# A change to a kernel

A Trainium2 kernel in raw Bass. Each change is traced through the code before it is run; then its result is given, and at the end why.

## The inputs

From the reference program:

~~~python
D_MODEL = 1024
BATCH = 1
SEQ = 512
DEPTH = 1
DEC_BATCH = 1
DEC_SEQ = 64
PAST_LEN = 512
CHUNK = 64
HEAD_DIM = 64
A_HEADS = 8
A_KV_HEADS = 2
A_GROUP = A_HEADS // A_KV_HEADS
WINDOW = 128
WIN_CHUNKS = WINDOW // CHUNK
B_HEADS = 4
D_FF = 2816
ROPE_THETA = 10000.0
RMS_EPS = 1e-6
Q_BLOCK = 128
A_Q_COLS = A_HEADS * HEAD_DIM
A_KV_COLS = A_KV_HEADS * HEAD_DIM
B_QK_COLS = 2 * B_HEADS * HEAD_DIM
B_V_COLS = B_HEADS * 2 * HEAD_DIM
IN_COLS = A_Q_COLS + 2 * A_KV_COLS + 2 * B_QK_COLS + B_V_COLS
MIX_WIDTH = A_Q_COLS + B_V_COLS
SCALE = HEAD_DIM ** -0.5
NEG = -1e30
kernel_name = "hybrid_swa_sink_diff_attn_macaron_step"
~~~

The reference program's inputs, by name, type and shape:

~~~text
x_prompt: float32 [1, 512, 1024]
x_sample: float32 [1, 64, 1024]
cache_a_k: float32 [1, 1, 128, 2, 64]
cache_a_v: float32 [1, 1, 128, 2, 64]
cache_b_k: float32 [1, 1, 512, 8, 64]
cache_b_v: float32 [1, 1, 512, 4, 128]
ffn1_norm: float32 [1, 1024]
ffn1_w_gate: float32 [1, 1024, 2816]
ffn1_w_up: float32 [1, 1024, 2816]
ffn1_w_down: float32 [1, 2816, 1024]
mix_norm: float32 [1, 1024]
w_in: float32 [1, 1024, 2304]
attn_sinks: float32 [1, 8]
lambda_q1: float32 [1, 64]
lambda_k1: float32 [1, 64]
lambda_q2: float32 [1, 64]
lambda_k2: float32 [1, 64]
subln_norm: float32 [1, 128]
w_out: float32 [1, 1024, 1024]
ffn2_norm: float32 [1, 1024]
ffn2_w_gate: float32 [1, 1024, 2816]
ffn2_w_up: float32 [1, 1024, 2816]
ffn2_w_down: float32 [1, 2816, 1024]
final_norm: float32 [1024]
~~~

## The kernel

This version passes the check below. Parts that the changes do not touch are left out, as marked.

~~~python
import concourse.bass as bass
import numpy as np
from concourse import mybir
from contextlib import ExitStack
FP32 = mybir.dt.float32
FP32R = mybir.dt.float32r
ALU = mybir.AluOpType
ACT = mybir.ActivationFunctionType
AX = mybir.AxisListType
P = 128
D_MODEL, D_FF = 1024, 2816
SEQ, DEC = 512, 64
TOK = SEQ + DEC
HALF = TOK // 2
# ... lines 15 to 18 left out
KF = D_FF // P
PLAIN = 5
PAIRED = 8
TAIL_FROM = 2 * PAIRED
TAIL = KF - TAIL_FROM
KH = KD // 2
# ... lines 25 to 31 left out
RAW_SLOTS, BIG_SLOTS = 3, 2
RAW_SMALL, RAW_BIG = 1280, 1536
RAW_WIDTH = 4608
PART = KH * P
PARTS = 7
H_TILES = PAIRED // 2 * PARTS // 2
# ... lines 38 to 57 left out
PERIODS = [("st", f) for f in range(PLAIN, PAIRED + 1)] + [("sd", 0, e) for e in range(KH)]
PERIODS += [("st", f) for f in range(PAIRED + 1, TAIL_FROM + 1)] + [("sd", 1, e) for e in range(KH)]
PERIODS += [("st", f) for f in range(TAIL_FROM + 1, KF)] + [("sd", 2, e) for e in range(KH - 1)]
N_PERIODS = len(PERIODS)
PERIOD_AT = {k: p for p, k in enumerate(PERIODS)}
BRIDGE = PERIOD_AT[("sd", 2, 0)]
SDS = sum(k[0] == "sd" for k in PERIODS)
ORDER = [KD - 2] + list(range(KD - 2)) + [KD - 1]
FINISHED = {BRIDGE: (0,), BRIDGE + 1: (1, 2), BRIDGE + 2: (3, 4)}
DOWN_SPLIT = 4
LATE = 2048
def k_tiles(p):
    return TAIL // 2 if p >= BRIDGE else KH
def period_key(ffn, p):
    return (PERIODS[p][0], ffn, *PERIODS[p][1:])
FIRST_TILES = 2
FIRST_BLOCKS = [("qk", b) for b in range(FIRST_TILES)] + [("v", c) for c in range(V_BLOCKS)]
def make_counts():
    loads, groups, units, split_after, landing, room = {}, {}, {}, [], {}, {}
    at = [0, 0, 0]
    run, landed = [None, 0, []], [0] * (RAW_SLOTS + BIG_SLOTS)
    def place(key, n_groups, n_units):
        kind = {"st": "big", "sd": "big", "dn": "dn"}.get(key[0], "small")
        if kind == "dn":
            room[key] = split_after[loads[("dn", key[1], KD - 2) if key[2] == KD - 1 else ("st", key[1], PLAIN)]]
        else:
# ... lines 84 to 86 left out
            slot = len(run[2]) % n_slots + (RAW_SLOTS if kind == "big" else 0)
            former = run[2][-n_slots] if len(run[2]) >= n_slots else run[1]
            landed[slot] += 16
            landing[key] = slot, landed[slot]
            if key == ("qk", 0):
                former = loads[("sd", 0, 2, KH - 3)]
# ... lines 93 to 99 left out
    for ffn in range(2):
# ... lines 101 to 103 left out
        for p in range(N_PERIODS):
# ... lines 105 to 108 left out
            place(period_key(ffn, p), 4, PARTS)
# ... lines 110 to 120 left out
LOAD, GROUP, UNIT, LANDING, ROOM = make_counts()
FFN1_UNITS = UNIT[("qk", 0)]
def raw_at(key):
    slot = LANDING[key][0]
    return RAW_SMALL * slot if slot < RAW_SLOTS else RAW_BIG * (slot - RAW_SLOTS)
H_EVENTS = [("B", 1), ("A", 1), ("A", 3), ("B", 3)]
H_EVENTS += [(e, f) for f in range(PLAIN, KF - 1, 2) for e in "BA"]
H_EVENTS += [("E", KF - 2), ("B", KF - 1), ("A", KF - 1)]
def h_count(ffn, e, f):
    return len(H_EVENTS) * ffn + H_EVENTS.index((e, f)) + 1
B11, B21, B22, Q5, Q7, Q6, Q4 = 4, 5, 6, 0, 1, 2, 3
def pair_slot(f, slot):
    if f < TAIL_FROM:
        return PARTS * (f % PAIRED // 2) + slot
    return (PARTS + 1) * ((f - TAIL_FROM) // 2) + slot + (slot >= B21)
# ... lines 136 to 141 left out
    kind = key[0]
    if kind == "gu":
        return (SPLIT_LAST, SPLIT_Z, SPLIT_X)[(2 * key[2] + key[3]) % 3]
    if kind in ("oa", "ob") or kind == "qk" and key[1] >= FIRST_TILES:
        return (SPLIT_X, SPLIT_Y, SPLIT_Z)[(GENERIC.index(key) - THREE_FROM) % 3]
    return (SPLIT_X, SPLIT_Y)[key[-1] % 2]
def split_free(key):
    kind = key[0]
    if kind == "gu":
        _, ffn, f, part = key
# ... lines 152 to 158 left out
    if kind == "qk" and key[1] < FIRST_TILES:
        return UNIT[("sd", 0, 2, KH - 2)] + (2, PARTS)[key[1]]
# ... lines 161 to 175 left out
def make_schedule():
    units, rounds = [], []
    for t in range(PAIRS):
        units += [("A", t, 0), ("A", t, 1), ("As", t, 0)]
    for h in range(B_HEADS):
        units += [("Bs", h, 0)] + [("B", h, i) for i in range(SEQ_TILES)] + [("L", h, 0)]
    events, done = [], [0]
    def step():
        heads = sum(e[0] == "L" for e in events)
        pairs = sum(e[0] == "O" and rounds[e[1]] in ends_a for e in events)
        if done[0] >= min(len(FILLERS) - 1, OB_FROM + heads):
            return False
        if done[0] >= OA_FROM and pairs < 2 * PAIRS:
            return False
        events.append(("k", *FILLERS[done[0]]))
        done[0] += 1
# ... lines 192 to 195 left out
    def score(n):
        kind, t, _ = units[n]
        last = TILES.index(f"qa{t}" if kind[0] == "A" else f"qb{t}")
        while done[0] < (last + 1) * KD + LEAD and step():
            pass
        events.append(("S", n))
    scored = [n for n, u in enumerate(units) if u[0] != "L"]
    ends_a = [(n, 1 if i == 1 else 0) for n, (kind, _, i) in enumerate(units) if (kind, i) == ("A", 1) or kind == "As"]
# ... lines 204 to 209 left out
    for at, n in enumerate(scored):
        kind, head, i = units[n]
        parts = 2 if kind == "A" else 1
# ... lines 213 to 230 left out
        if kind == "B" and i == SEQ_TILES - 1:
# ... lines 232 to 281 left out
def leaves_after(n, part):
    kind, _, i = UNITS[n]
    return kind[1:] == "s" or (kind == "A" and i == 1 and part == 1) or (kind == "B" and i == SEQ_TILES - 1)
def hybrid_step(nc, a, o):
    stack = ExitStack()
    with stack:
# ... lines 288 to 293 left out
        w_hi = sb("w_hi", [P, PARTS * PART], FP32R)
        w_lo = sb("w_lo", [P, PARTS * PART], FP32R)
# ... lines 296 to 302 left out
        with ExitStack() as ffn_mem:
            c_hi = sb("c_hi", [P, KH, PARTS, HALF], FP32R, ffn_mem)
            c_lo = sb("c_lo", [P, KH, PARTS, HALF], FP32R, ffn_mem)
            h_hi = sb("h_hi", [P, H_TILES, TOK], FP32R, ffn_mem)
# ... lines 307 to 310 left out
        pair_hi, pair_lo = (h.rearrange("p s (t n) -> p (s t) n", t=2) for h in (h_hi, h_lo))
        snaps = comb[:, 1]
        snap_g = snaps[:, 0:4, :].rearrange("p (b t) n -> p b t n", b=2)
        snap_u = snaps[:, 4:6, :]
        comb_flat = comb[:, 0].rearrange("p c n -> p (c n)")
        w_sum = comb_flat[:, 0:2 * PART].rearrange("p (s n) -> p s n", s=2)
        loaded_sums = (raw[:, RAW_WIDTH - 2 * PART:RAW_WIDTH], comb_flat[:, 2 * PART:4 * PART])
        late = c_lo[:].rearrange("p j c n -> p (j c n)")
        late_hi, late_lo = (late[:, LATE + n * TAIL * P:LATE + (n + 1) * TAIL * P] for n in range(2))
        down_raw = (raw[:, BIG_SLOTS * RAW_BIG:BIG_SLOTS * RAW_BIG + DOWN_SPLIT * P],
                    comb_flat[:, 4 * PART:4 * PART + (TAIL - DOWN_SPLIT) * P])
        with ExitStack() as att_mem:
# ... lines 323 to 346 left out
            st = am("st", [P, 2, 8, 4])
# ... lines 348 to 356 left out
        acc = stack.enter_context(nc.psum_tensor("acc", [P, 8, BANK], FP32))
# ... lines 358 to 376 left out
        c_ready = sem("c_ready")
# ... lines 378 to 383 left out
        q_ready = sem("q_ready")
# ... lines 385 to 399 left out
        hhi_ready = sem("hhi_ready")
        h_ready = sem("h_ready")
# ... lines 402 to 448 left out
        A_BANK, B_BANK, C_BANK = (0, 4), (1, 5), (2, 6)
        PRODUCTS = ((A_BANK, 0, B11), (C_BANK, 3, Q5), (A_BANK, 4, Q6), (B_BANK, 1, B21), (A_BANK, 5, Q7),
                    (C_BANK, 2, B22), (A_BANK, 6, Q4))
        P1, P5, P6, P2, P7, P3, P4 = range(PARTS)
        def period_weights(ffn, p):
            kind, *at = PERIODS[p]
            if kind == "st":
# ... lines 456 to 459 left out
        def width(p):
            return k_tiles(p) * P
        def slots_of(t):
            return t[:].rearrange("p (s n) -> p s n", s=PARTS)
# ... lines 464 to 471 left out
        def down_halves(d):
            return (w_hi, w_lo) if d == KD - 2 else (late_hi, late_lo)
        def down_cols(t, d, part):
            first, last = ((0, DOWN_SPLIT), (DOWN_SPLIT, TAIL))[part]
            if d == KD - 2:
                return slots_of(t)[:, first:last, PART - P:PART]
            return t[:, first * P:last * P].rearrange("p (s n) -> p s n", n=P)
        def down_k(d, k):
            return k * PART + PART - P if d == KD - 2 else k * P
        def down_src(part):
            return down_raw[part].rearrange("p (s n) -> p s n", n=P)
        def side_of(p):
            return (p + 1) % 2
# ... lines 485 to 489 left out
        def wait_up_free(engine, ffn, f):
            if f % 2:
                engine.wait_ge(h_ready, h_count(ffn, "B", f))
            else:
                engine.wait_ge(h_full, KF * ffn + f + 1)
        def part_cols(n):
            return slice(n * PART, (n + 1) * PART)
        def tile_bank(b):
            return T_BANK if b == 1 else 0
        def tile_users(b):
            name = TILES[b]
            return [n for n, u in enumerate(UNITS) if u[0] != "L" and (
                name == "ka" and u[0][0] == "A" or name == f"qa{u[1]}" and u[0][0] == "A"
                or name[1] == "b" and int(name[2]) == u[1] and u[0][0] == "B")]
# ... lines 504 to 506 left out
        order_at = {n: i for i, n in enumerate(bank_order)}
        score_at = {n: i for i, n in enumerate(score_order)}
        probs_count = {n: i + 1 + sum(UNITS[x][0] == "A" for x in score_order[:i + 1]) for i, n in enumerate(score_order)}
        leaves = [ROUNDS[e[1]][0] for e in EVENTS if e[0] == "O" and leaves_after(*ROUNDS[e[1]])]
        pieces = [n for e, n in ((e[0], ROUNDS[e[1]][0] if e[0] == "O" else e[1]) for e in EVENTS
                                 if e[0] == "L" or e[0] == "O" and leaves_after(*ROUNDS[e[1]]))
                  if e == "L" or UNITS[n][0][0] == "A"]
        mix_count = {n: i + 1 for i, n in enumerate(pieces)}
        copy_count = {n: i + 1 for i, n in enumerate(n for n in leaves if UNITS[n][0][0] == "B")}
        def wait_outputs_left(pe, n):
            if UNITS[n][0][0] == "A":
# ... lines 518 to 533 left out
        def _(sp):
# ... lines 535 to 540 left out
            def load_parts(ffn, p):
                slot = LANDING[period_key(ffn, p)][0] - RAW_SLOTS
                n = width(p)
                sp.dma_start(loaded_sums[slot][:, 0:2 * n], period_weights(ffn, p)[:, 3 * n:5 * n]).then_inc(parts_in[slot], 16)
# ... lines 545 to 549 left out
            def load_ffn(ffn):
# ... lines 551 to 558 left out
                for p in range(N_PERIODS):
# ... lines 560 to 564 left out
                    if p == 1:
                        sp.wait_ge(c_ready, KH * (ffn + 1))
# ... lines 567 to 615 left out
                if i == 2:
                    sp.wait_ge(rope_done, len(TILES))
                    h = B_HEADS - 1
                    sp.dma_start(o["bk_p"][h], k_b[:, h % 2, :]).then_inc(k_stored[h], 16)
                    sp.dma_start(o["bk_s"], k_all_b[:, :, PAST:PAST + DEC]).then_inc(bs_stored, 16)
            load_ffn(1)
            for t in range(2):
                tok = slice(t * HALF, (t + 1) * HALF)
                for d in range(Y_GP, KD, 2):
                    sp.wait_ge(y_ready, (KD - Y_GP) * t + d - Y_GP + 2)
                    sp.dma_start(o["y"][:, d:d + 2, tok], res[:, d:d + 2, tok]).then_inc(y_stored, 16)
                    if d == KD - 4:
                        sp.wait_ge(y_gp, Y_GP * (t + 1))
                        sp.dma_start(o["y"][:, 0:Y_GP, tok], res[:, 0:Y_GP, tok]).then_inc(y_stored, 16)
            sp.wait_ge(y_stored, 16 * 2 * (1 + (KD - Y_GP) // 2))
            sp.wait_ge(kv_stored, KV_STORES)
            sp.wait_ge(bs_stored, 16)
            for h in range(B_HEADS):
                sp.wait_ge(k_stored[h], 16)
        @block.tensor
        def _(pe):
            def block_ready(key):
                pe.wait_ge(split_ready, GROUP[key] + 1)
            def feature_products(bank, base, k_in_block, hi, lo, k, first, last, token_halves=(0, 1)):
                col = base + k_in_block * P
                for n, (w_part, x_part) in enumerate(((w_hi, hi), (w_hi, lo), (w_lo, hi))):
                    for t in token_halves:
                        m = nc.tensor.matmul(acc[:, bank + t, 0:HALF], w_part[:, col:col + P],
                                             x_part[:, k, t * HALF:(t + 1) * HALF],
                                             start=first and n == 0, stop=last and n == 2)
                return m
            def token_sums(norm, bank):
                pe.wait_ge(ssq_added, KD * (norm + 1))
                for tt in range(TOK_TILES):
                    n_tok = P if tt < SEQ_TILES else DEC
                    m = nc.tensor.matmul(acc[0:n_tok, bank, tt:tt + 1], ssq[:, tt * P:tt * P + n_tok], ones[:, 0:1],
                                         start=True, stop=True)
                m.then_inc(sum_done, 1)
            def spread_roots(norm, bank):
                pe.wait_ge(diag_ready, norm + 1)
                for t in range(2):
                    m = nc.tensor.matmul(acc[:, bank + t, 0:HALF], ones[:], sq[:, t * HALF:(t + 1) * HALF],
                                         start=True, stop=True)
                m.then_inc(spread, 1)
            def gate_up_block(ffn, f, part, steps=range(KD)):
                key = ("gu", ffn, f, part)
                bank = 4 * (f % 2) + 2 * part
                if steps[0] == 0:
                    block_ready(key)
                    if f >= 2:
                        pe.wait_ge((g_out, u_out)[part], KF * ffn + f - 1)
                    elif ffn and f == 0:
                        pe.wait_ge(res_ready, DOWNS + KD - 3 + part)
                    elif f == 1 and part == 1:
                        pe.wait_ge(r_ready, NORMS_BEFORE[ffn] + 1)
                for k in steps:
                    if f == 0 and part == 0:
                        pe.wait_ge(u_ready, norms_u(2 * ffn) + k + 1)
                    if f == 0 and (part, k) == (1, KD - 2 + (ffn == 0)):
                        token_sums(2 * ffn, NORM_BANK)
                    if f == 1 and part == 0 and k == SPREAD_AT:
                        spread_roots(2 * ffn, NORM_BANK)
                    m = feature_products(bank, split_base(key), k, h_hi, h_lo, X_AT + k, k == 0, k == KD - 1)
                    if f == PLAIN - 1 and part == 1 and k == 0:
                        m.then_inc(x0_free, 1)
                if steps[-1] == KD - 1:
                    m.then_inc(block_used, 1)
            def wait_period_banks(ffn, p, n):
                if n not in (P1, P5, P2):
                    return
                if p < 2:
                    pe.wait_ge(u_out, KF * ffn + PLAIN + p - 1)
                    return
                former = PERIODS[p - 2]
                if former[0] == "st":
                    if n == P1:
                        pe.wait_ge(c21_out, st_count(ffn, former[1]) + 1)
                    else:
# ... lines 694 to 728 stand in the diff
                hi, lo = down_halves(d)
                for n, (w_part, x_part) in enumerate(((hi, pair_hi), (hi, pair_lo), (lo, pair_hi))):
                    for t in token_halves:
                        at = pair_slot(f, B21) + t if f % 2 else pair_slot(f, B11) + t
                        m = nc.tensor.matmul(acc[:, DOWN_BANK[t], 0:HALF], w_part[:, col:col + P], x_part[:, at, :],
                                             start=k == 0 and n == 0, stop=k == TAIL - 1 and n == 2)
                return m
            def wait_down(ffn, d, k):
                key = ("dn", ffn, d)
                if k in (0, DOWN_SPLIT):
                    pe.wait_ge(split_ready, GROUP[key] + 1 + (k > 0))
                if d == KD - 2:
                    pe.wait_ge(h_ready, h_count(ffn, *(("A", KF - 5), ("A", KF - 5), ("A", KF - 3), ("A", KF - 3),
                                                       ("E", KF - 2), ("B", KF - 1))[k]))
                elif k == 0:
                    pe.wait_ge(res_ready, DOWNS_BEFORE[ffn] + 1)
            def down_block(ffn, d):
                for k in range(TAIL):
                    wait_down(ffn, d, k)
                    m = down_products(ffn, d, k)
                m.then_inc(block_used, 1)
            def ffn(ffn_no):
                for f in range(PLAIN):
                    for steps in (range(KD - 2), range(KD - 2, KD)) if ffn_no and f == 0 else (range(KD),):
                        gate_up_block(ffn_no, f, 0, steps)
                        gate_up_block(ffn_no, f, 1, steps)
                for p in range(N_PERIODS):
                    if p == BRIDGE:
                        down_block(ffn_no, KD - 2)
                    period_products(ffn_no, p)
            def last_down_block():
                for t in range(2):
                    for k in range(TAIL):
                        if t == 0:
                            wait_down(1, KD - 1, k)
                        elif k == TAIL - 2:
                            final_sums(0)
                        m = down_products(1, KD - 1, k, (t,))
                    m.then_inc(last_half, 1)
                final_spread(0)
                final_sums(1)
                final_spread(1)
            def wait_sds(ffn_no):
                pe.wait_ge(d_first, SDS * (ffn_no + 1))
                pe.wait_ge(d_second, SDS * (ffn_no + 1))
            def final_sums(t):
                if t == 0:
                    wait_sds(1)
                    pe.wait_ge(ssq_added, KD * 4 - 1)
                pe.wait_ge(last_sq, t + 1)
                for tt in range(HALF_TILES):
                    n_tok = min(P, HALF - tt * P)
                    tok = slice(t * HALF + tt * P, t * HALF + tt * P + n_tok)
                    nc.tensor.matmul(acc[0:n_tok, FINAL_BANK + t, tt:tt + 1], ssq[:, tok], ones[:, 0:1],
                                     start=True, stop=False)
                    m = nc.tensor.matmul(acc[0:n_tok, FINAL_BANK + t, tt:tt + 1], sq[:, tok], ones[:, 0:1],
                                         start=False, stop=True)
                m.then_inc(sum_done, 1)
            def final_spread(t):
                pe.wait_ge(diag_ready, 4 + t)
                for bank in (COPY_BANK, SPREAD_BANK):
                    m = nc.tensor.matmul(acc[:, bank + t, 0:HALF], ones[:], sq[:, t * HALF:(t + 1) * HALF],
                                         start=True, stop=True)
                    m.then_inc(spread, 1)
            pe.wait_ge(set_up, 1)
            for _ in range(WARM_UP):
                nc.tensor.matmul(acc[:, NORM_BANK, 0:P], ones[:], ones[:], start=True, stop=True)
            ffn(0)
            down_block(0, KD - 1)
            def tile_step(b, k):
                if k == 0:
                    block_ready(("qk", b))
                    if b == 1:
                        pe.wait_ge(res_ready, DOWNS)
                    elif b == 2:
                        pe.wait_ge(v_out, TOK_TILES + V_BANK.index(0) + 1)
                    elif b > 2:
                        pe.wait_ge(x_out, b)
# ... lines 807 to 821 left out
            for c in range(2):
                for kc in range(2):
                    key = ("v", 2 * c + kc)
                    block_ready(key)
                    for tt in range(TOK_TILES):
# ... lines 827 to 834 left out
                        for k in range(V_K):
                            kg = V_K * kc + k
                            tok = slice(tt * P, tt * P + n_tok)
                            for n, (x_part, w_part) in enumerate(((u_hi, w_hi), (u_hi, w_lo), (u_lo, w_hi))):
                                m = nc.tensor.matmul(
                                    acc[0:n_tok, V_BANK[tt], 0:V_HALF], x_part[:, kg, tok],
                                    w_part[:, split_base(key) + k * V_HALF:split_base(key) + (k + 1) * V_HALF],
# ... lines 842 to 845 left out
            def scores(n):
                kind, t, i = UNITS[n]
                bank = pair(n)
                names = ("ka", f"qa{t}") if kind[0] == "A" else (f"kb{t}", f"qb{t}")
# ... lines 850 to 855 left out
                if kind == "A":
# ... lines 857 to 868 left out
                elif kind == "B":
# ... lines 870 to 878 left out
            def transposes(r):
                n, part = ROUNDS[r]
                kind, t, i = UNITS[n]
                pe.wait_ge(probs_ready, probs_count[n] - (1 if kind == "A" and part == 0 else 0))
# ... lines 883 to 887 left out
                if kind == "A":
# ... lines 889 to 894 left out
                elif kind == "B":
# ... lines 896 to 903 left out
            def values(r):
# ... lines 905 to 910 left out
                if kind == "A":
# ... lines 912 to 926 left out
                elif kind == "B":
# ... lines 928 to 962 left out
            def ob_step(d, k):
# ... lines 964 to 982 left out
                col = split_base(("ob", d // 2)) + ((d % 2) * KH - KH) * P
                m = feature_products(bank, col, KH + k, mix_hi, mix_lo, KH + k, k == 0, k == KH - 1)
# ... lines 985 to 1009 left out
        def _(act):
# ... lines 1011 to 1015 left out
            def hi_block(key):
                base, width = split_base(key), block_width(key)
                hi_cols(w_hi[:, base:base + width], raw[:, raw_at(key):raw_at(key) + width], key, split_free(key))
            def former_used(ffn, p, n):
                if p == 0:
                    return UNIT[("gu", ffn, PLAIN - 1, int(n not in (P2, P7)))] + 1
                return UNIT[period_key(ffn, p - 1)] + n + 1
            def hi_loaded_sums(ffn, p):
                slot, count = LANDING[period_key(ffn, p)]
                act.wait_ge(raw_sum[slot - RAW_SLOTS], count)
                act.wait_ge(block_used, former_used(ffn, p, P7))
                nc.scalar.activation(parts_of(w_hi, P5, P7 - P5, p), loaded_of(ffn, p), ACT.Copy).then_inc(hi_ready, 1)
            def hi_sums(ffn, p):
                act.wait_ge(sum_ready, 2 * (N_PERIODS * ffn + p) + 2)
                act.wait_ge(block_used, former_used(ffn, p, P3))
                nc.scalar.activation(parts_of(w_hi, P6, P3 - P6, p), w_sum[:, :, 0:width(p)], ACT.Copy).then_inc(hi_ready, 1)
            def hi_a1(ffn, p):
                hi_cols(parts_of(w_hi, P1, P2 - P1, p), raw_of(ffn, p)[:, 1:3, :], period_key(ffn, p),
                        former_used(ffn, p, P2))
            def hi_a22(ffn, p):
                hi_cols(slots_of(w_hi)[:, P4, 0:width(p)], raw_of(ffn, p)[:, 0, :], period_key(ffn, p),
                        former_used(ffn, p, P4))
            def hi_down(ffn, d, part):
                act.wait_ge(down_in, 32 * (2 * ffn + d - (KD - 2) + 1))
                act.wait_ge(block_used, UNIT[("st", ffn, KF - 1)] + ((DOWN_SPLIT, TAIL)[part] if d == KD - 2 else PARTS))
# ... lines 1041 to 1073 left out
            def pair_hi_b(ffn_no, f):
# ... lines 1075 to 1077 left out
                elif f in (PAIRED + 1, 2 * PAIRED + 1):
                    act.wait_ge(block_used, UNIT[("sd", ffn_no, f // PAIRED - 1, KH - 1)] + PARTS)
                at = pair_slot(f, B21)
                nc.scalar.activation(pair_hi[:, at:at + 2, :], side[:, 6:8, :], ACT.Copy).then_inc(hhi_ready, 1)
            def pair_hi_a(ffn_no, f):
                act.wait_ge(q_ready, KF // 2 * ffn_no + f // 2 + 1)
                at, n = pair_slot(f, Q5), a_parts(f)
                nc.scalar.activation(pair_hi[:, at:at + n, :], side[:, 0:n, :], ACT.Copy).then_inc(hhi_ready, 1)
            def pair_hi_e(ffn_no, f):
                act.wait_ge(h_full, KF * ffn_no + f + 1)
                at = pair_slot(f, B11)
                nc.scalar.activation(pair_hi[:, at:at + 2, :], side[:, 4:6, :], ACT.Copy).then_inc(hhi_ready, 1)
            def comb_hi(ffn_no, j):
                act.wait_ge(comb_ready, KH * ffn_no + j + 1)
                b = comb[:, j % 2]
                nc.scalar.activation(c_hi[:, j, 0, :], b[:, 0, :], ACT.Copy)
                nc.scalar.activation(c_hi[:, j, 1:PARTS, :], b[:, 2:PARTS + 1, :], ACT.Copy).then_inc(chi_ready, 1)
# ... lines 1095 to 1111 left out
                        comb_hi(ffn_no, f)
                    if f and f + 2 < PLAIN:
                        hi_block(("gu", ffn_no, f + 2, 0))
                    if f == 1:
                        pair_hi_b(ffn_no, f)
                    if f % 2:
                        pair_hi_a(ffn_no, f)
                else:
                    hi_a1(ffn_no, 0)
                    hi_loaded_sums(ffn_no, 0)
                    silu(ffn_no, f)
                    pair_hi_b(ffn_no, f - 1)
            def snap(to, ffn_no, p, n):
                key = period_key(ffn_no, p)
                wait_snap_free(ffn_no, p, n)
                act.wait_ge(block_used, UNIT[key] + n + 1)
                scale = (1.0 if key[0] == "st" else 0.5) * (-1.0 if n in (P5, P7) else 1.0)
                nc.scalar.activation(to, acc[:, PRODUCTS[n][0][side_of(p)], 0:HALF], ACT.Copy,
                                     scale=scale).then_inc(snapped, 1)
            def take_c21(ffn_no, p):
                f = PERIODS[p][1]
                act.wait_ge(block_used, UNIT[period_key(ffn_no, p)] + PARTS)
                wait_up_free(act, ffn_no, f - 1)
                nc.scalar.activation(up[:, 0:HALF], acc[:, A_BANK[side_of(p)], 0:HALF], ACT.Copy,
                                     scale=-1.0).then_inc(c21_out, 1)
            def wait_snap_free(ffn_no, p, n):
                if n in (P1, P6):
                    if p == 0:
                        act.wait_ge(c_ready, KH * (ffn_no + 1))
                    elif p > 1:
                        former = PERIODS[p - 2]
                        if former[0] == "st":
                            act.wait_ge(g_out, KF * ffn_no + former[1] + 1)
                        else:
                            act.wait_ge(d_part, 3 * sd_count(ffn_no, *former[1:]) + 2)
                elif p:
                    former = PERIODS[p - 1]
                    if former[0] == "st":
                        act.wait_ge(u_out, KF * ffn_no + former[1] + 1)
                    else:
                        act.wait_ge(d_part, 3 * sd_count(ffn_no, *former[1:]) + (1 if n == P5 else 3))
            def period(ffn_no, p):
                former = PERIODS[p - 1] if p else ("st", PLAIN - 1)
                f = former[1] if former[0] == "st" else None
                if p == 0:
                    hi_sums(ffn_no, p)
                elif f is not None:
                    take_c21(ffn_no, p - 1)
                hi_a22(ffn_no, p)
                if p and f is not None:
                    silu(ffn_no, f)
                snap(snap_g[:, p % 2, 0, :], ffn_no, p, P1)
                snap(snap_u[:, 1, :], ffn_no, p, P5)
                snap(snap_g[:, p % 2, 1, :], ffn_no, p, P6)
                if p == BRIDGE - 1:
                    pair_hi_e(ffn_no, KF - 2)
                    hi_down(ffn_no, KD - 2, 0)
                    snap(snap_u[:, 0, :], ffn_no, p, P7)
                    hi_down(ffn_no, KD - 2, 1)
                    hi_a1(ffn_no, p + 1)
                    silu(ffn_no, KF - 1)
                    take_c21(ffn_no, p)
                    pair_hi_b(ffn_no, KF - 1)
                    hi_loaded_sums(ffn_no, p + 1)
                    pair_hi_a(ffn_no, KF - 1)
                    hi_sums(ffn_no, p + 1)
                    return
                if f is not None and f % 2:
                    pair_hi_b(ffn_no, f)
                hi_a1(ffn_no, p + 1)
                snap(snap_u[:, 0, :], ffn_no, p, P7)
                hi_loaded_sums(ffn_no, p + 1)
                if f is not None and f % 2:
                    pair_hi_a(ffn_no, f)
                hi_sums(ffn_no, p + 1)
            def late_period(ffn_no, p):
                last = p == N_PERIODS - 1
                done = FINISHED[p]
                hi_a22(ffn_no, p)
# ... lines 1191 to 1205 stand in the diff
                elif ffn_no == 0:
                    hi_block(("qk", 0))
                snap(snap_u[:, 0, :], ffn_no, p, P7)
                if not last:
                    hi_loaded_sums(ffn_no, p + 1)
                    hi_sums(ffn_no, p + 1)
            def residual_next(norm, d, count):
                act.wait_ge(res_ready, count + d + 1)
                act.wait_ge(ssq_added, KD * norm + d)
                u_hi_part(norm, d)
                nc.scalar.activation(sq[:], res[:, d, :], ACT.Square).then_inc(sq_ready, 1)
            def wait_finished(ffn_no, i):
                d = ORDER[i]
                if d >= KD - 2:
                    act.wait_ge(res_ready, DOWNS_BEFORE[ffn_no] + d - (KD - 2) + 1)
                    return
                n = sd_count(ffn_no, 2, d // 2)
                if d % 2 == 0:
                    act.wait_ge(d_first, n + 1)
                else:
                    act.wait_ge(d_part, 3 * n + 3)
                    act.wait_ge(d_second, n + 1)
            def next_hi(ffn_no, i):
                wait_finished(ffn_no, i)
                u_hi_part(1, ORDER[i])
            def next_square(ffn_no, i):
                norm = 2 * ffn_no + 1
                wait_finished(ffn_no, i)
                if i < 2:
                    act.wait_ge(h_ready, h_count(ffn_no, "A", KF - 1))
                else:
                    act.wait_ge(ssq_added, KD * norm + i - 1)
                nc.scalar.activation((sq, h_even)[i % 2], res[:, ORDER[i], :], ACT.Square).then_inc(sq_ready, 1)
            def ffn(ffn_no):
                for f in range(PLAIN):
                    plain_gate_up(ffn_no, f)
                for p in range(BRIDGE):
                    period(ffn_no, p)
                for p in range(BRIDGE, N_PERIODS):
                    late_period(ffn_no, p)
                for i in (KD - 3, KD - 2):
                    if ffn_no == 0:
                        next_hi(ffn_no, i)
                    next_square(ffn_no, i)
                if ffn_no == 0:
                    hi_block(("qk", 1))
                    next_hi(ffn_no, KD - 1)
                    next_square(ffn_no, KD - 1)
            ffn(0)
            rms(1, TOK_SUM_BANK)
            hi_block(("v", 0))
            row_of_roots(1, V_SUM_BANK)
            hi_block(("v", 1))
            for c in range(2):
                for kc in range(2):
                    key = ("v", 2 * c + kc)
                    if kc == 0:
                        hi_block(two_on(key))
                        if c == 1:
                            nc.scalar.preload_act_table_set("natural_log_exp_and_others")
                            act.wait_ge(lam_sums, 2)
                            nc.scalar.activation(lam[:, 2:4], lam[:, 0:2], ACT.Exp).then_inc(lam_exp, 1)
                    if kc == 1:
                        for tt in range(TOK_TILES):
                            n_tok = P if tt < SEQ_TILES else DEC
                            if tt < TOK_TILES - 1:
                                act.wait_ge(v_done, (TOK_TILES - 1) * c + tt + 1)
                            else:
                                hi_block(two_on(key))
                                act.wait_ge(block_used, UNIT[key] + 1)
                            act.wait_ge(col_done, 4)
                            nc.scalar.activation(v_new[0:n_tok, tt, c * V_HALF:(c + 1) * V_HALF],
                                                 acc[0:n_tok, V_BANK[tt], 0:V_HALF], ACT.Copy,
                                                 scale=r_col[0:n_tok, 1, tt:tt + 1]).then_inc(v_out, 1)
            def exps(n):
                kind, t, i = UNITS[n]
                sl = score_at[n]
                par = sl % 2
                act.wait_ge(max_ready, sl + 1)
# ... lines 1285 to 1288 left out
                if kind == "A":
                    nc.scalar.activation(st[:, par, 3, :], st[:, par, 2, :], ACT.Exp)
                    for s in range(4):
                        m = nc.scalar.activation(pr[:, 256 * s:256 * (s + 1)],
                                                 acc[:, bank + s // 2, 256 * (s % 2):256 * (s % 2 + 1)], ACT.Exp,
                                                 scale=SCALE, bias=st[:, par, 1, s:s + 1],
                                                 accum_out=st[:, par, 4, s:s + 1])
                elif kind == "As":
                    nc.scalar.activation(st[:, par, 3, 0:1], st[:, par, 2, 0:1], ACT.Exp)
                    m = nc.scalar.activation(pr[:, 0:A_PAST + DEC], acc[:, bank, 0:A_PAST + DEC], ACT.Exp,
                                             scale=SCALE, bias=st[:, par, 1, 0:1], accum_out=st[:, par, 4, 0:1])
                elif kind == "B":
                    for e in range(2):
                        m = nc.scalar.activation(pr[:, BANK * e:BANK * e + (i + 1) * P], acc[:, bank + e, 0:(i + 1) * P],
                                                 ACT.Exp, scale=SCALE, bias=st[:, par, 1, e:e + 1],
                                                 accum_out=st[:, par, 4, e:e + 1])
                else:
                    m = nc.scalar.activation(pr[:, 0:TOK].rearrange("p (c n) -> p c n", c=2),
                                             acc[:, bank:bank + 2, 0:HALF], ACT.Exp,
                                             scale=SCALE, bias=st[:, par, 1, 0:1], accum_out=st[:, par, 4, 0:1])
                m.then_inc(exp_done, 1)
            def copy_turned(r):
# ... lines 1311 to 1322 left out
                else:
                    cols = slice(P if kind == "A" and i == 0 else 0, BANK if kind == "A" else (i + 1) * P)
                    m = nc.scalar.activation(pt[:, cols], acc[:, T_BANK, cols], ACT.Copy)
                m.then_inc(probs_t_ready, 1)
            def outputs(r):
# ... lines 1328 to 1331 left out
                if kind[0] == "B":
# ... lines 1333 to 1403 left out
        def _(dve):
# ... lines 1405 to 1412 left out
            def lo_block(key):
                base, width = split_base(key), block_width(key)
                lo_cols(w_lo[:, base:base + width], raw[:, raw_at(key):raw_at(key) + width],
                        w_hi[:, base:base + width], GROUP[key])
            def lo_a1(ffn, p):
                lo_cols(parts_of(w_lo, P1, P2 - P1, p), raw_of(ffn, p)[:, 1:3, :], parts_of(w_hi, P1, P2 - P1, p),
                        GROUP[period_key(ffn, p)])
            def lo_loaded_sums(ffn, p):
                lo_cols(parts_of(w_lo, P5, P7 - P5, p), loaded_of(ffn, p), parts_of(w_hi, P5, P7 - P5, p),
                        GROUP[period_key(ffn, p)] + 1)
            def lo_sums(ffn, p):
                lo_cols(parts_of(w_lo, P6, P3 - P6, p), w_sum[:, :, 0:width(p)], parts_of(w_hi, P6, P3 - P6, p),
                        GROUP[period_key(ffn, p)] + 2)
            def lo_a22(ffn, p):
                cols = slots_of(w_lo)[:, P4, 0:width(p)]
                lo_cols(cols, raw_of(ffn, p)[:, 0, :], slots_of(w_hi)[:, P4, 0:width(p)], GROUP[period_key(ffn, p)] + 3)
# ... lines 1429 to 1431 left out
            def weight_sums(ffn, p):
                key = period_key(ffn, p)
                made = 2 * (N_PERIODS * ffn + p)
                slot, count = LANDING[key]
                dve.wait_ge(raw_sum[slot - RAW_SLOTS], count)
                dve.wait_ge(raw_in[slot], count)
                if p == 0:
                    dve.wait_ge(c_ready, KH * (ffn + 1))
# ... lines 1440 to 1481 left out
            def hidden(ffn_no, f):
# ... lines 1483 to 1487 left out
                if f % 2 == 0 and f:
                    dve.wait_ge(h_ready, h_count(ffn_no, "A", f - 1))
                elif ffn_no and f == 0:
                    dve.wait_ge(h_ready, len(H_EVENTS))
# ... lines 1492 to 1501 left out
            def pair_lo_b(ffn_no, f):
                dve.wait_ge(hhi_ready, h_count(ffn_no, "B", f))
                at = pair_slot(f, B21)
                nc.vector.tensor_tensor(pair_lo[:, at:at + 2, :], side[:, 6:8, :], pair_hi[:, at:at + 2, :].bitcast(FP32),
                                        ALU.subtract).then_inc(h_ready, 1)
            def pair_lo_a(ffn_no, f):
                dve.wait_ge(q_ready, KF // 2 * ffn_no + f // 2 + 1)
                dve.wait_ge(hhi_ready, h_count(ffn_no, "A", f))
                at, n = pair_slot(f, Q5), a_parts(f)
                nc.vector.tensor_tensor(pair_lo[:, at:at + n, :], side[:, 0:n, :], pair_hi[:, at:at + n, :].bitcast(FP32),
                                        ALU.subtract).then_inc(h_ready, 1)
            def pair_lo_e(ffn_no, f):
                dve.wait_ge(h_full, KF * ffn_no + f + 1)
                dve.wait_ge(hhi_ready, h_count(ffn_no, "E", f))
                at = pair_slot(f, B11)
                nc.vector.tensor_tensor(pair_lo[:, at:at + 2, :], side[:, 4:6, :], pair_hi[:, at:at + 2, :].bitcast(FP32),
                                        ALU.subtract).then_inc(h_ready, 1)
            def combine(ffn_no, j):
                b = comb[:, j % 2]
                if j > 1 or ffn_no:
                    dve.wait_ge(c_ready, KH * ffn_no + max(j - 1, 0))
# ... lines 1523 to 1534 left out
            def combine_lo(ffn_no, j):
# ... lines 1536 to 1538 left out
                nc.vector.tensor_tensor(c_lo[:, j, 0, :], b[:, 0, :], c_hi[:, j, 0, :].bitcast(FP32), ALU.subtract)
                nc.vector.tensor_tensor(c_lo[:, j, 1:PARTS, :], b[:, 2:PARTS + 1, :],
                                        c_hi[:, j, 1:PARTS, :].bitcast(FP32), ALU.subtract).then_inc(c_ready, 1)
# ... lines 1542 to 1583 left out
            def take_c22(ffn_no, p):
                f = PERIODS[p][1]
# ... lines 1586 to 1588 left out
            def take_c1(ffn_no, p):
                f = PERIODS[p][1]
                dve.wait_ge(block_used, UNIT[period_key(ffn_no, p)] + P3 + 1)
                dve.wait_ge(h_full, KF * ffn_no + f)
                bank = B_BANK[side_of(p)]
                nc.vector.tensor_tensor(halves(gate[:, :]), acc[:, bank:bank + 2, 0:HALF], snap_g[:, p % 2],
                                        ALU.add).then_inc(g_out, 1)
            def add_first(ffn_no, p, step):
                _, c, e = PERIODS[p]
# ... lines 1598 to 1600 left out
                if step == 0:
# ... lines 1602 to 1605 left out
                    nc.vector.tensor_tensor(halves(one), halves(one), snap_g[:, p % 2], ALU.add).then_inc(d_part, 1)
# ... lines 1607 to 1610 left out
                else:
                    dve.wait_ge(block_used, UNIT[period_key(ffn_no, p)] + P3 + 1)
                    dve.wait_ge(d_part, parts + 2)
                    bank = B_BANK[side_of(p)]
                    nc.vector.scalar_tensor_tensor(out=halves(one), in0=acc[:, bank:bank + 2, 0:HALF], scalar=0.5,
                                                   in1=halves(one), op0=ALU.mult, op1=ALU.add).then_inc(d_first, 1)
            def add_second(ffn_no, p):
                _, c, e = PERIODS[p]
                dve.wait_ge(block_used, UNIT[period_key(ffn_no, p)] + PARTS)
                two = res[:, 2 * e + 1, 0:HALF]
                nc.vector.scalar_tensor_tensor(out=two, in0=acc[:, A_BANK[side_of(p)], 0:HALF], scalar=-0.5, in1=two,
                                               op0=ALU.mult, op1=ALU.add).then_inc(d_second, 1)
            def period(ffn_no, p):
                former = PERIODS[p - 1] if p else ("st", PLAIN - 1)
                f = former[1] if former[0] == "st" else None
# ... lines 1626 to 1629 left out
                if p >= 2 and PERIODS[p - 2][0] == "st" and PERIODS[p - 2][1] in ONE_LATER:
                    pair_lo_a(ffn_no, PERIODS[p - 2][1])
# ... lines 1632 to 1654 left out
                if f in (PAIRED - 1, TAIL_FROM - 1):
                    pair_lo_a(ffn_no, f)
                if PERIODS[p][0] == "st":
# ... lines 1658 to 1756 left out
            def maxima(n):
# ... lines 1758 to 1761 left out
                s = st[:, par]
                dve.wait_ge(scores_done, sl + 1)
                if kind == "A":
# ... lines 1765 to 1776 left out
                elif kind == "B":
# ... lines 1778 to 1781 left out
                if kind[0] == "A":
# ... lines 1783 to 1787 left out
                else:
                    cols = slice(0, 2 if kind == "B" else 1)
                    nc.vector.tensor_scalar(s[:, 1, cols], s[:, 0, cols], -SCALE, None, ALU.mult).then_inc(max_ready, 1)
            def normalise(n):
# ... lines 1792 to 1794 left out
                s = st[:, par]
                pr = probs[:, par, :]
                dve.wait_ge(exp_done, sl + 1)
                cols = slice(0, {"A": 4, "As": 1, "B": 2, "Bs": 1}[kind])
                if kind[0] == "A":
                    then(nc.vector.tensor_tensor(s[:, 4, cols], s[:, 4, cols], s[:, 3, cols], ALU.add))
                inv = inv_sum[:, t % 2, i, :] if kind == "B" else s[:, 5, cols]
                then(nc.vector.reciprocal(inv, s[:, 4, cols]))
                if kind == "A":
# ... lines 1804 to 1810 left out
                elif kind == "B":
# ... lines 1812 to 1822 left out
            def outputs(r):
# ... lines 1824 to 1827 left out
                if kind[0] == "B":
# ... lines 1829 to 1831 left out
                if kind[0] == "A":
# ... lines 1833 to 1949 left out
        def _(gp):
            steps = [0]
            def then(ins):
                steps[0] += 1
                ins.then_inc(gp_step, 1)
                gp.wait_ge(gp_step, steps[0])
# ... lines 1956 to 1963 left out
            def sums(norm):
                gp.wait_ge(sum_done, SUMS_BEFORE[norm])
                if norm != 2:
                    gp.wait_ge(h_ready, h_count(norm // 2, "A", KF - 1))
# ... lines 1968 to 1973 left out
            def add_weights(ffn):
                for p in range(N_PERIODS):
                    key = period_key(ffn, p)
                    slot, count = LANDING[key]
                    gp.wait_ge(parts_in[slot - RAW_SLOTS], count)
                    n = 2 * width(p)
                    nc.gpsimd.dma_start(loaded_sums[slot - RAW_SLOTS][:, 0:n], period_weights(ffn, p)[:, 0:n],
                                        accum_op=ALU.add).then_inc(raw_sum[slot - RAW_SLOTS], 16)
# ... lines 1982 to 1991 left out
            for b, name in enumerate(TILES):
                gp.wait_ge(turn_done, b + 1)
                for part in range(6):
                    cols = slice(part * TOK // 6, (part + 1) * TOK // 6)
                    steps[0] += 1
                    nc.gpsimd.tensor_tensor(turned[:, cols], turned[:, cols], trig[:, 1, cols],
                                            ALU.mult).then_inc(gp_step, 1)
                gp.wait_ge(gp_step, steps[0])
# ... lines 2000 to 2004 left out
                else:
                    slot = int(name[2]) % 2
                    former = [n for c in range(b) if TILES[c][0:2] == name[0:2] and int(TILES[c][2]) % 2 == slot
# ... lines 2008 to 2010 left out
                    if name[0] == "k":
                        if int(name[2]) >= 2:
                            gp.wait_ge(k_stored[int(name[2]) - 2], 16)
                        rotated(k_b[:, slot, :])
                        m = nc.gpsimd.tensor_tensor(k_all_b[:, int(name[2]), PAST:PAST + DEC], rope_x[:, SEQ:TOK],
                                                    turned[:, SEQ:TOK], ALU.add)
                    else:
                        dst = q_a if name[1] == "a" else q_b
                        then(rotated(dst[:, slot, :]))
# ... lines 2020 to 2042 left out
ONE_LATER = tuple(f for f in range(PLAIN, KF - 1, 2) if f not in (PAIRED - 1, TAIL_FROM - 1))
# ... lines 2044 to 2049 left out
last_round = {u: r for r, (u, _) in enumerate(ROUNDS)}
units_bs = [n for n, u in enumerate(UNITS) if u[0] == "Bs"]
HEAD_ORDER = np.concatenate([np.arange(0, 16), np.arange(32, 48), np.arange(16, 32), np.arange(48, 64)])
def kernel(**inputs):
# ... lines 2054 to 2062 left out
    def gate_up_blocks(g, u):
        g, u = (tiled(w, P)[PLAIN:].reshape(KF - PLAIN, P, 2, PART) for w in (g, u))
        return np.stack([u[:, :, 1], g[:, :, 0], g[:, :, 1], u[:, :, 0], u[:, :, 0]], axis=2).reshape(KF - PLAIN, P, 5 * PART)
# ... lines 2066 to 2147 left out
~~~

## The check

Each version is built for the chip and then run in the instruction-level simulator with its race detector on. The run must end, and the outputs must be finite and agree with the reference within bounds. A version can fail by a data race, a semaphore race, a deadlock, NaN or inf, wrong values, a read of memory that it has not written, or a refusal by the build. The simulator fills memory that was never written with NaN and refuses most reads of bytes that still belong to an earlier tile.

## Change 1, to the kernel above

~~~diff
--- before.py
+++ after.py
@@ -694,35 +694,48 @@
                         pe.wait_ge(g_out, KF * ffn + former[1] + 1)
                 else:
                     pe.wait_ge(d_second if n == P1 else d_first, sd_count(ffn, *former[1:]) + 1)
-            def period_products(ffn, p):
+            def product_steps(ffn, p, n, steps):
                 key = period_key(ffn, p)
                 group, snaps = GROUP[key], 4 * (N_PERIODS * ffn + p)
-                for n, (banks, c, slot) in enumerate(PRODUCTS):
+                banks, c, slot = PRODUCTS[n]
+                if steps[0] == 0:
                     pe.wait_ge(split_ready, group + {P1: 1, P5: 2, P6: 3, P2: 1, P7: 2, P3: 3, P4: 4}[n])
                     wait_period_banks(ffn, p, n)
                     if n in (P6, P7, P3, P4):
                         pe.wait_ge(snapped, snaps + {P6: 1, P3: 2, P7: 3, P4: 4}[n])
-                    for k in range(k_tiles(p)):
-                        if p == 0:
-                            pe.wait_ge(c_ready, KH * ffn + k + 1)
-                        elif key[0] == "sd" and key[3] == 0:
-                            f = PAIRED * key[2] + 2 * k + 1
-                            if f == KF - 1:
-                                if n in (P1, P5):
-                                    pe.wait_ge(h_ready, h_count(ffn, *(("E", f - 1) if n == P1 else ("A", f))))
-                            elif n == P1:
-                                pe.wait_ge(h_ready, max(h_count(ffn, "A", f), h_count(ffn, "B", f)))
-                        if key[0] == "st":
-                            x_hi, x_lo = c_hi[:, k, c, :], c_lo[:, k, c, :]
+                for k in steps:
+                    if p == 0:
+                        pe.wait_ge(c_ready, KH * ffn + k + 1)
+                    elif key[0] == "sd" and key[3] == 0 and n in (P1, P5):
+                        f = PAIRED * key[2] + 2 * k + 1
+                        if f == KF - 1:
+                            pe.wait_ge(h_ready, h_count(ffn, *(("E", f - 1) if n == P1 else ("A", f))))
                         else:
-                            at = pair_slot(PAIRED * key[2] + 2 * k, slot)
-                            x_hi, x_lo = pair_hi[:, at, :], pair_lo[:, at, :]
-                        col = n * PART + k * P
-                        for e, (w_part, x_part) in enumerate(((w_hi, x_hi), (w_hi, x_lo), (w_lo, x_hi))):
-                            m = nc.tensor.matmul(acc[:, banks[side_of(p)], 0:HALF], w_part[:, col:col + P],
-                                                 x_part, start=n in (P1, P5, P2) and k == 0 and e == 0,
-                                                 stop=k == k_tiles(p) - 1 and e == 2, skip_group_check=True)
+                            pe.wait_ge(h_ready, h_count(ffn, "B" if n == P1 else "A", f))
+                    if key[0] == "st":
+                        x_hi, x_lo = c_hi[:, k, c, :], c_lo[:, k, c, :]
+                    else:
+                        at = pair_slot(PAIRED * key[2] + 2 * k, slot)
+                        x_hi, x_lo = pair_hi[:, at, :], pair_lo[:, at, :]
+                    col = n * PART + k * P
+                    for e, (w_part, x_part) in enumerate(((w_hi, x_hi), (w_hi, x_lo), (w_lo, x_hi))):
+                        m = nc.tensor.matmul(acc[:, banks[side_of(p)], 0:HALF], w_part[:, col:col + P],
+                                             x_part, start=n in (P1, P5, P2) and k == 0 and e == 0,
+                                             stop=k == k_tiles(p) - 1 and e == 2, skip_group_check=True)
+                if steps[-1] == k_tiles(p) - 1:
                     m.then_inc(block_used, 1)
+            def period_products(ffn, p):
+                kind, *at = PERIODS[p]
+                n_k = k_tiles(p)
+                if kind == "sd" and at[1] == 0:
+                    for steps in (range(n_k - 1), range(n_k - 1, n_k)):
+                        for n in (P1, P5):
+                            product_steps(ffn, p, n, steps)
+                    rest = range(P6, PARTS)
+                else:
+                    rest = range(PARTS)
+                for n in rest:
+                    product_steps(ffn, p, n, range(n_k))
             def down_products(ffn, d, k, token_halves=(0, 1)):
                 f = TAIL_FROM + k
                 col = down_k(d, k)
@@ -1191,15 +1204,15 @@
                 if p == BRIDGE:
                     hi_down(ffn_no, KD - 1, 0)
                     hi_down(ffn_no, KD - 1, 1)
-                elif ffn_no == 0:
-                    next_hi(ffn_no, done[0])
                 snap(snap_g[:, p % 2, 0, :], ffn_no, p, P1)
                 if p > BRIDGE:
+                    if ffn_no == 0:
+                        next_hi(ffn_no, done[0])
                     next_square(ffn_no, done[0])
                 snap(snap_u[:, 1, :], ffn_no, p, P5)
+                snap(snap_g[:, p % 2, 1, :], ffn_no, p, P6)
                 if ffn_no == 0:
                     next_hi(ffn_no, done[-1])
-                snap(snap_g[:, p % 2, 1, :], ffn_no, p, P6)
                 next_square(ffn_no, done[-1])
                 if not last:
                     hi_a1(ffn_no, p + 1)
~~~

### Trace

1. Hunks in order.
   - PE: `period_products` is cut into `product_steps(ffn, p, n, steps)`. It touches `split_ready`, `snapped`, `c_ready`, `h_ready`, `block_used`, the A/B/C banks and `pair_hi`/`pair_lo`.
   - PE: for `sd` periods with e = 0, the `h_ready` wait becomes `h_count(ffn, "B" if n == P1 else "A", f)`, where it was the max of A and B at P1.
   - PE: in those periods P1 and P5 run k = 0..n_k-2 each, then the last k each.
   - ACT `late_period`: `next_hi(done[0])` moves behind the P1 snap, and the P6 snap moves ahead of `next_hi(done[-1])`.

2. Numbers. KF = 22, KH = 4, TAIL_FROM = 16, TAIL = 6. `PERIODS`: st 5..8 are p 0..3, sd 0 is p 4..7, st 9..16 is p 8..15, sd 1 is p 16..19, st 17..21 is p 20..24, sd 2 is p 25..27. BRIDGE = 25. Counts from `H_EVENTS`: B1=1, A1=2, A3=3, B3=4, B5=5, A5=6, B7=7, A7=8, and on to B15=15, A15=16, B17=17, A17=18, B19=19, A19=20, E20=21, B21=22, A21=23. The periods changed on PE are p = 4, 16 and 25.

3. Do the interleaved accumulation groups disturb each other? P1 uses `A_BANK` = (0, 4) and P5 uses `C_BANK` = (2, 6). At p = 4, `side_of` is 1, so banks 4 and 6. Each has `start` at k = 0, e = 0 only. The Trainium skill's PSUM page says `first_mm` clears bits only in its own 2 KiB bank, so P5's start in bank 6 leaves bank 4's sum alone. `P6` adds to bank 4 without a start, after P1 ends and `snapped` >= snaps+1. The groups stand.

4. Do the `block_used` counts keep their meaning? The increment sits under `if steps[-1] == k_tiles(p) - 1`. Second round: P1 with range(3, 4) increments, then P5 does. At p = 25, k_tiles = 3 and the last range is (2, 3). There are still seven increments in the old order, so `UNIT[key] + n + 1` holds for the snaps.

5. Can P5's early waits block P1? P5 now waits `split_ready` group+2 and its bank wait before P1's last k. At p = 4, group+2 comes from the loaded sums of p = 4; their ACT half waits `former_used(..., P7)`, a unit of p = 3. The bank wait is `g_out` for st 7, made by `take_c1` for p = 2. Neither needs P1 of p = 4. At p = 25, `g_out` for st 20 needs p = 23. No cycle appears on the printed lines.

6. What does P1 read in an `sd` period? `(A_BANK, 0, B11)` has slot B11 = 4, so it reads `pair_hi[:, at, :]` and `pair_lo[:, at, :]` with `at = pair_slot(8*c + 2*k, 4)`. At c = 0, k = 3 this is the pair f = 6/7: 7*3+4 = 25.

7. Which event writes tile 25? `pair_hi_b`/`pair_lo_b` for f = 7 start at `pair_slot(f, B21)` = 21+5 = 26 and cover 26 and 27, not 25. `pair_hi_a`/`pair_lo_a` start at `pair_slot(f, Q5)` = 21 and cover `a_parts(f)` tiles. `a_parts` is left out. The E event exists only for KF-2 = 20. Seven tiles are needed for this pair and B gives two, so A must give 21..25. `wait_down` agrees: k = 0 and k = 2 read the B11 tiles of f = 16 and 18 and wait for A 17 and A 19. B11 therefore belongs to A, except for the last pair, where E writes it.

8. First trips at p = 4, P1. k = 0: f = 1, waits 1, while A1 is 2; k = 1: f = 3, waits 4, past A3; k = 2: f = 5, waits 5, while A5 is 6. Are A1 and A5 ordered otherwise? For k = 2, f = 5 is in `ONE_LATER`, so `pair_lo_a(5)` is traced at the head of DVE `period(2)`. P1 needs group+1 of p = 4, whose `hi_a1(4)` is in ACT `period(3)`, so the DVE lo half is later than period 2. A1 is older still. These reads are covered.

9. Last trip, k = 3: P1 waits `h_ready` >= 7, which is B7. A7 is 8. Does another PE wait already imply A7?
   - P5's first round waits `h_ready` 2, 3 and 6 for A1, A3 and A5. None reaches 8.
   - P5's own k = 3 waits A7, but the loop `for n in (P1, P5)` puts it after P1's k = 3.
   - `c21_out` for st 7 concerns p = 2 and is made in ACT `period(3)` before the pair copies.
   - `split_ready` group+1: its ACT half `hi_a1(4)` precedes `pair_hi_a(7)`.
   - `split_ready` group+2: its ACT half `hi_loaded_sums(4)` also precedes `pair_hi_a(7)`, since the code has `hi_loaded_sums(ffn_no, p + 1)` and then `pair_hi_a(ffn_no, f)`.

10. The remaining cover would be on DVE. If `lo_loaded_sums(4)` were issued after `pair_lo_a(7)`, group+2 would imply A7. The DVE period's order in lines 1632 to 1654 and after 1658 is left out. ACT has the loaded sums first, then A. `pair_lo_a(7)` must wait for ACT's A7 copy, which lies behind those loaded sums. Splitting k = 3 off also gains time only if group+2 arrives before A7. The printed lines give no order between ACT's write of tile 25 plus DVE's write of its lo part, and PE's reads.

11. Middle case, p = 16, c = 1: k = 3 gives f = 15, P1 waits B15 = 15, and A15 is 16. `pair_lo_a(15)` is likewise issued in the immediately preceding period (f == TAIL_FROM-1), so the same gap repeats. Tile 25 then holds pair 6/7 from before, so stale finite values could be read.

12. p = 25: `down_block(ffn_no, KD - 2)` precedes it on PE and waits A19, E20 and B21. P1's k = 0, 1, 2 (A17, A19, E20) are covered. P5 waits A21 at its last k. P2 and P3 read B21/B22 tiles, at or below A21. This period is sound.

13. ACT reorder. At p = 26 and 27, `next_hi(done[0])` still precedes `next_square(done[0])`, and `next_hi(done[-1])` precedes its square. `wait_finished` there depends on outputs of earlier sd 2 periods: FINISHED[26] = (1, 2) maps to d = 0, 1, from e = 0 at p = 25. Taking the P6 snap earlier waits only for PE unit P6, which needs the P1 snap, already issued. `d_part`/`d_first` for p = 25 need the P1, P5, P6 and P7 snaps of p = 25, issued in the previous ACT period. The reorder introduces no visible cycle.

14. Weighing. The banks, counts, ACT order and bridge period hold. The weak place is P1 at the last k of p = 4 and p = 16, which waits for B while its B11 tile is written by the following A event. A race report on `h_hi`/`h_lo` is expected first. The reservation is the unseen DVE order of step 10, which could hide it.

Verdict before the run: it fails with a data race (chance of passing: 24 in 100).

### Result

The version failed with a data race.

~~~text
RaceCondition: Single-core race (core 0)
READ(h_hi) without proper synchronization with prior op WRITE(h_hi) which is Activation instruction #91, but this READ is only synchronized with Activation instructions through #90.
Prior Instruction I-9210 : ACT Activation wait:S[q_ready]>=4 out=[dt.float32r@h_hi_set+6048:[[8064, 128], [1, 1440]]] in=[dt.float32@side_set:[[2304, 128], [1, 1440]], 0, 1, 0] func=ActivationFunctionType.Copy  update:S[hhi_ready]++1
Current Instruction I-1372 :  PE Matmult wait:S[h_ready]>=7 out=[dt.float32@acc_set+2048:[[4096, 128], [1, 288]]] in=[dt.float32r@h_hi_set+7200:[[8064, 128], [1, 288]], dt.float32r@w_hi_set+384:[[3584, 128], [1, 128]]] start_tensor_calc=False stop_tensor_calc=False tile_size=(128, 128) tile_position=(0, 0) 
~~~

## Trying a fix

Step 9 found it, on step 7's tiles. PE waits `h_ready` >= 7 (B7); ACT waits `q_ready` >= 4 (A7). ACT writes h_hi from 6048 = 21*288, 1440 long: tiles 21..25; PE reads 7200 = 25*288. P1 must wait for A, and step 11's period likewise.

~~~diff
--- before.py
+++ after.py
@@ -712,5 +712,5 @@
                             pe.wait_ge(h_ready, h_count(ffn, *(("E", f - 1) if n == P1 else ("A", f))))
                         else:
-                            pe.wait_ge(h_ready, h_count(ffn, "B" if n == P1 else "A", f))
+                            pe.wait_ge(h_ready, h_count(ffn, "A", f))
                     if key[0] == "st":
                         x_hi, x_lo = c_hi[:, k, c, :], c_lo[:, k, c, :]
~~~

P1 at k = 3 now waits for 8 at p = 4 and 16 at p = 16, after both halves of the A tiles. The B tiles are first read by P2, after P5's last A wait, which exceeds every B count needed. The split into rounds stays. A7 comes from ACT and DVE work of period 3, so no cycle is visible there. The remaining risk is the reordered `late_period`, whose DVE partner is largely left out. Chance of passing: 84 in 100.

The patched version passed the check.

The run passed, so the A count closes the race without a deadlock in the simulator; the patched version was not run on a chip. It cures the fault. It gives up P1's start on B alone, and keeps the split rounds and P5's early first round; P5's own wait now repeats P1's outside the last pair. "The B tiles are first read by P2" fails at p = 25, where `down_block` reads them first, behind its own waits. No run tested the ACT reorder alone.

## Why change 1 failed

P1 and P5 both read tiles of the A event, except for the last pair's `B11`, which E writes. A read must be ordered after the event that writes its tile, by its own wait or through another, and B's count is one lower than A's from f = 5 on. Before the change, P1 waited for the larger of the two counts at each k outside the last pair, and P5 came after it.

The deciding rule comes from the code and the message. The architecture page of the Trainium skill calls unsynchronised concurrent access a real hazard, so a chip could multiply old or half-written data (not run).

The trace in hindsight. The forecast was right. Step 9 decided it: 7 against 8, with P5's A7 wait issued after P1's read. Step 7's inference that A writes 21 to 25 is confirmed by the five-tile write.

False words in step 13: "Taking the P6 snap earlier waits only for PE unit P6". `wait_snap_free` also waits, for P6, on `g_out` or `d_part` of p - 2; the P1 snap already made that same wait, so the conclusion holds.

Steps 8 and 10 rested on left-out DVE lines. The result settles step 10's doubt: nothing there hid the race. Step 11's second place, p = 16, is not named by the message; the patched version waits for 16 there.

To carry over. When a wait on one counter is narrowed per product, map each product's operand tile to the event that writes it and compare that count with the new wait, including the last k, where no later event has yet been awaited. Where the new wait is lower, another wait must imply the event.
